# A change to a kernel

A Trainium2 kernel in Tile. Each change is traced through the code before it is run; then its result is given, and at the end why.

## The inputs

From the reference program:

~~~python
D_MODEL = 1024
BATCH = 1
SEQ = 1024
DEPTH = 2
CHUNK = 64
EPS = 1e-6
GMLP_BLOCK = 128
A_HEADS = 4
A_WIDTH = D_MODEL // 2
A_HEAD_DIM = A_WIDTH // A_HEADS
POOL_WINDOWS = (2, 4, 8, 16)
B_GROUPS = len(POOL_WINDOWS)
B_WIDTH = D_MODEL // 2
B_GROUP_DIM = B_WIDTH // B_GROUPS
AB_IN_WIDTH = 2 * A_WIDTH + B_WIDTH
AB_OUT_WIDTH = A_WIDTH + B_WIDTH
RWKV_HEAD_DIM = 64
RWKV_HEADS = D_MODEL // RWKV_HEAD_DIM
DECAY_RANK = max(32, round(1.8 * D_MODEL ** 0.5 / 32) * 32)
AAA_RANK = max(32, round(1.8 * D_MODEL ** 0.5 / 32) * 32)
MV_RANK = max(32, round(1.3 * D_MODEL ** 0.5 / 32) * 32)
GATE_RANK = max(32, round(0.6 * D_MODEL ** 0.8 / 32) * 32)
GN_EPS = 64e-5
FFN_HIDDEN = ((8 * D_MODEL // 3 + 255) // 256) * 256
N_EVEN = (DEPTH + 1) // 2
N_ODD = DEPTH // 2
kernel_name = "hybrid_gmlp_pool_rwkv7_stream_encoder"
~~~

The reference program's inputs, by name, type and shape:

~~~text
x: float32 [1, 1024, 1024]
mix_norm: float32 [2, 1024]
ffn_norm: float32 [2, 1024]
final_norm: float32 [1024]
ab_w_in: float32 [1, 1024, 1536]
ab_w_out: float32 [1, 1024, 1024]
sgu_gain: float32 [1, 512]
sgu_w_s: float32 [1, 4, 128, 128]
sgu_bias: float32 [1, 4, 128]
pool_w: float32 [1, 4, 128, 128]
pool_scale: float32 [1, 512]
rwkv_mu: float32 [1, 6, 1024]
rwkv_w_r: float32 [1, 1024, 1024]
rwkv_w_k: float32 [1, 1024, 1024]
rwkv_w_v: float32 [1, 1024, 1024]
rwkv_w_o: float32 [1, 1024, 1024]
rwkv_w0: float32 [1, 1024]
rwkv_w1: float32 [1, 1024, 64]
rwkv_w2: float32 [1, 64, 1024]
rwkv_a0: float32 [1, 1024]
rwkv_a1: float32 [1, 1024, 64]
rwkv_a2: float32 [1, 64, 1024]
rwkv_g1: float32 [1, 1024, 160]
rwkv_g2: float32 [1, 160, 1024]
rwkv_k_k: float32 [1, 1024]
rwkv_k_a: float32 [1, 1024]
rwkv_r_k: float32 [1, 16, 64]
rwkv_ln_w: float32 [1, 1024]
rwkv_ln_b: float32 [1, 1024]
rwkv_v0: float32 [0, 1024]
rwkv_v1: float32 [0, 1024, 32]
rwkv_v2: float32 [0, 32, 1024]
ffn_w_gate: float32 [2, 1024, 2816]
ffn_w_up: float32 [2, 1024, 2816]
ffn_w_down: float32 [2, 2816, 1024]
~~~

## The kernel

This version passes the check below. Parts that the changes do not touch are left out, as marked.

~~~python
import math
from contextlib import ExitStack
import concourse.bass as bass
import concourse.tile as tile
from concourse import mybir
from concourse.masks import make_identity
from concourse._compat import with_exitstack
F32 = mybir.dt.float32
F32R = mybir.dt.float32r
AF = mybir.ActivationFunctionType
ALU = mybir.AluOpType
PSUM = bass.MemoryType.PSUM
DRAM = bass.MemoryType.DRAM
P = 128
D = 1024
T = 1024
KT = D // P
HT = 512
NF = 2816 // P
EPS = 1e-6
GN_EPS = 64e-5
DEC = math.exp(-0.5)
WINS = (2, 4, 8, 16)
MD = "adadadad"
ML = "dpddpddp"
RATIO = 2.8
INV = 5
FINE = 2
LR = (5, 8)
GA = (8, 8)
B0 = (2, 2)
RATE = (0.7, 0.7)
NP0 = 5
NP1 = 2
@with_exitstack
def tile_trunk(
# ... lines 37 to 40 left out
    rwkv_w2, rwkv_a0, rwkv_a1, rwkv_a2, rwkv_g1, rwkv_g2, rwkv_k_k, rwkv_k_a, rwkv_r_k,
    rwkv_ln_w, rwkv_ln_b, ffn_w_gate, ffn_w_up, ffn_w_down, out,
):
    nc = tc.nc
    act, dve, pool, pe, sp = nc.scalar, nc.vector, nc.gpsimd, nc.tensor, nc.sync
    x = x.flatten_outer_dims()
    out = out.flatten_outer_dims()
    def open_pool(**kw):
        es = ExitStack()
        return es.enter_context(tc.tile_pool(reuse_waits="tile", **kw)), es
    def bc(ap, shape):
        return ap.to_broadcast(shape)
    const = ctx.enter_context(tc.tile_pool(name="const", bufs=1, side="left"))
    wst = ctx.enter_context(tc.tile_pool(name="wst", bufs=3, side="left"))
    dram = ctx.enter_context(tc.tile_pool(name="dram", bufs=1, space=DRAM))
    ident = const.tile([P, P], F32, name="ident")
    make_identity(nc, ident)
    ones = const.tile([P, P], F32, name="ones")
    pool.memset(ones, 1.0)
    onesd = const.tile([P, 1], F32, name="onesd")
    pool.memset(onesd, 1.0 / D)
    mhalf = const.tile([P, 16], F32, name="mhalf")
    pool.memset(mhalf, -0.5)
    C_MIX, C_FFN, C_MU, C_W0, C_A0, C_KK, C_KA, C_RK, C_LNB = 0, 16, 32, 80, 88, 96, 104, 112, 120
    vec = const.tile([P, P], F32, name="vec")
    vec2 = const.tile([P, 8], F32, name="vec2")
    omv = const.tile([P, P], F32, name="omv")
    hfv = const.tile([P, 16], F32, name="hfv")
    def col(c):
        return vec[:, c : c + 1]
    plan, raws, ready, pos = [], {}, {}, [0]
    acts, dests, splits = set(), {}, {}
    def push(key, parts, view=lambda t: t, dest=None):
        plan.append((key, parts, view, dest))
    def load_at(i):
        if i >= len(plan) or i in raws:
            return
        if plan[i][0][0] in acts and plan[i][0][0] not in dests:
            return
        raw = wst.tile([P, D], F32, tag="raw", name="raw")
        for dst, src in plan[i][1]:
            act.dma_start(dst(raw), src)
        raws[i] = raw
    def whl():
        return wst.tile([P, D], F32R, tag="whi", name="whi"), wst.tile([P, D], F32R, tag="wlo", name="wlo")
    def split_at(i):
        if i >= len(plan) or i in ready:
            return
        load_at(i)
        if i not in raws:
            return
        key, _, view, dest = plan[i]
        raw = raws[i]
        hi, lo = (dest or whl)()
        splits.get(key[0], lambda i, *t: split(*t))(key[1], view(raw), view(hi), view(lo))
        ready[i] = hi, lo
    def take(key):
        i = pos[0]
        assert plan[i][0] == key, (plan[i][0], key)
        pos[0] += 1
        split_at(i)
        load_at(i + 1)
        if i + 1 in raws:
            load_at(i + 2)
        split_at(i + 1)
        return ready.pop(i)
    def split(src, hi, lo, eng=None):
        act.activation(hi, src, AF.Copy)
        (eng or dve).tensor_tensor(out=lo, in0=src, in1=hi.bitcast(F32), op=ALU.subtract)
    def stack(los):
        def go(n, src, dst, _):
            act.activation(dst, src, AF.Copy)
            r = los[n]
            dve.tensor_tensor(out=dst[r], in0=src[r], in1=dst[r].bitcast(F32), op=ALU.subtract)
        return go
    splits["wa2"] = stack([slice(64, 128), slice(0, 64)])
    splits["g2b"] = stack([slice(32, 64)])
    def colblk(w, m, n=P):
        return [(
            lambda raw: raw.rearrange("p (k m) -> p k m", m=P)[:, :, :n],
            w[:, m : m + n].rearrange("(k p) m -> p k m", p=P),
        )]
    def rowblk(w, r0, n=P):
        return [(lambda raw: raw[:n], w[r0 : r0 + n, :])]
    def kpair(w, kp, c0):
        return [(
            lambda raw: raw.rearrange("p (k m) -> p k m", k=2),
            w[kp * 256 : (kp + 1) * 256, c0 : c0 + 512].rearrange("(k p) m -> p k m", p=P),
        )]
    def v3(t):
        return t.rearrange("p (k m) -> p k m", m=P)
    w_in, w_out_ = ab_w_in[0], ab_w_out[0]
    ORD_Z = [11, 10, 9, 8]
    for h in range(2):
        for kp in range(4):
            push(("v0", h, kp), kpair(w_in, kp, 512))
    for m in ORD_Z + [0, 1, 2, 3]:
        push(("in", m), colblk(w_in, m * P))
    for hf in range(2):
        for m in range(8):
            push(("out", hf, m), colblk(w_out_, m * P))
    GROUPS = [list(range(a, min(a + 3, 18))) for a in range(0, 18, 3)] + [[18, 19], [20, 21]]
    def ffn_events(groups):
        for gi, g in enumerate(groups):
            for f in g:
                if gi == 0 or f != g[0]:
                    yield "g", f
                yield "u", f
            if gi + 1 < len(groups):
                yield "g", groups[gi + 1][0]
            yield "d", g
    def push_ffn_event(l, h, kind, f):
        if kind == "g":
            push(("g", l, h, f), colblk(ffn_w_gate[l], f * P))
        elif kind == "u":
            push(("u", l, h, f), colblk(ffn_w_up[l], f * P))
        else:
            for ff in f:
                push(("d", l, h, ff), rowblk(ffn_w_down[l], ff * P), dest=lambda: dests["d"]())
    def push_ffn(l, h, groups=GROUPS):
        for e in ffn_events(groups):
            push_ffn_event(l, h, *e)
    def push_lowrank(h):
        for n in range(2):
            push(("wa1", h, n), [(lambda raw: raw, wa_d[n])])
    def push_gate(h):
        push(("g1", h), colblk(rwkv_g1[0], 0))
        push(("g1b", h), [
            (lambda raw, i=i: v3(raw)[:, :, i * 32 : i * 32 + 32],
             rwkv_g1[0][:, 128:160].rearrange("(k p) m -> p k m", p=P)) for i in range(3)
        ], lambda t: v3(t)[:, :, :96])
    def push_proj(h, nxt):
        push(("g2", h), rowblk(rwkv_g2[0], 0))
        push(("g2b", 0, h), [(lambda raw, i=i: raw[i * 32 : i * 32 + 32], rwkv_g2[0][128:160, :]) for i in range(3)],
             lambda t: t[:96], lambda: (wst.tile([P, D], F32R, tag="whi", name="whi"),) * 2)
        for n, w in enumerate((rwkv_w2, rwkv_a2)):
            push(("wa2", n, h), [(lambda raw, i=i: raw[i * 64 : i * 64 + 64], w[0]) for i in range(2)],
                 dest=lambda n=n: (dests["wa2"](n),) * 2)
        for m in range(8):
            push(("k", h, m), colblk(rwkv_w_k[0], m * P))
            push(("r", h, m), colblk(rwkv_w_r[0], m * P))
        pieces = push_act(*nxt)
        for cb in range(2):
            for kp in range(4):
                push(("v", h, cb, kp), kpair(rwkv_w_v[0], kp, cb * 512))
                if kp % 2:
                    next(pieces, None)
    def push_act(key, src):
        acts.add(key)
        for i in range(4):
            yield push((key, i), [(lambda raw: raw.rearrange("p (k t) -> p k t", k=2), src[:, 2 * i : 2 * i + 2, :])],
                 dest=lambda i=i: dests[key](i))
    def groups_of(first):
        rest = list(range(first, 18))
        return [[f] for f in range(first)], [rest[i : i + 3] for i in range(0, len(rest), 3)], [18, 19], [20, 21]
    n0, n1, a, b = groups_of(NP0)
    G0B = n0, n1 + [a], [b]
    n0, n1, a, b = groups_of(NP1)
    G1A = n0, n1, [a], [b]
    wa_d = [dram.tile([P, D], F32, name=f"wa_d{n}") for n in range(2)]
    y_d = [dram.tile([P, KT, HT], F32, name=f"y_d{h}") for h in range(2)]
    h_d = {(h, i): dram.tile([P, KT, HT], F32, name=f"h_d{h}{i}") for h in range(2) for i in range(2)}
    n_d = [dram.tile([P, KT, HT], F32, name=f"n_d{h}") for h in range(2)]
    def push_beside(h, events):
        for i, e in enumerate(events):
            if i == LR[h]:
                push_lowrank(h)
            if i == GA[h]:
                push_gate(h)
            e()
    def push_o(h):
        return [lambda m=m: push(("o", h, m), colblk(rwkv_w_o[0], m * P)) for m in range(8)]
    push_ffn(0, 0)
    def push_f(l, h, groups):
        return [lambda e=e: push_ffn_event(l, h, *e) for e in ffn_events(groups)]
    push_beside(0, push_f(0, 1, G0B[0]))
    push_proj(0, ("n0", n_d[0]))
    push_ffn(0, 1, G0B[1])
    list(push_act(("y", 0), y_d[0]))
    push_ffn(0, 1, G0B[2])
    push_beside(1, push_o(0) + push_f(1, 0, G1A[0]))
    push_proj(1, ("n1", n_d[1]))
    push_ffn(1, 0, G1A[1])
    list(push_act(("y", 1), y_d[1]))
    push_ffn(1, 0, G1A[2])
    for e in push_o(1):
        e()
    push_ffn(1, 0, G1A[3])
    push_ffn(1, 1)
    nt = ctx.enter_context(tc.tile_pool(name="nt", bufs=1, side="left"))
    xlp, xlp_es = open_pool(name="xl0", bufs=1, side="left")
    hb_pool, hb_es = open_pool(name="hb", bufs=1, side="left")
    actp, actp_es = open_pool(name="act0", bufs=1, side="left")
    ha_pool, ha_es = open_pool(name="ha", bufs=1, side="left")
    hB = hb_pool.tile([P, KT, HT], F32, name="hB")
    hA = ha_pool.tile([P, KT, HT], F32, name="hA")
    H = [hA, hB]
    psum = {}
    def open_psum(name, tags):
        es = ExitStack()
        pl = es.enter_context(tc.tile_pool(name=name, bufs=1, space=PSUM, reuse_waits="tile"))
        psum["pool"], psum["tags"] = pl, tags
        return es
    def pst(tag):
        t, n = psum["tags"][tag]
        return psum["pool"].tile([P, HT], F32, tag=t, bufs=n, name=t)
    def mmt():
        return pst("mm")
    def auxt():
        return pst("aux")
    DENSE = {"mm": ("mm", 5), "aux": ("aux", 3)}
    MIXED = {"mm": ("mm", 3), "aux": ("sm", 3), "sm": ("sm", 3)}
    PROJ = {"mm": ("mm", 3), "aux": ("aux", 4), "bo": ("bo", 1)}
    ps_es = open_psum("psd0", DENSE)
    def hsl(h):
        return slice(h * HT, (h + 1) * HT)
    def mm3(o, whi, wlo, xhi, xlo, first, last):
        pe.matmul(o, whi, xhi, start=first, stop=False)
        pe.matmul(o, whi, xlo, start=False, stop=False)
        pe.matmul(o, wlo, xhi, start=False, stop=last)
    def rsqrt(t):
        pool.tensor_tensor(out=t, in0=t, in1=mhalf[:, : t.shape[1]], op=ALU.pow)
    def norm_sums(h):
        acc = nt.tile([P, HT], F32, tag="nacc", bufs=1, name="nacc")
        act.activation(acc, H[h][:, 0, :], AF.Square)
        for k in range(1, KT):
            sq = nt.tile([P, HT], F32, tag="nsq", bufs=2, name="nsq")
            act.activation(sq, H[h][:, k, :], AF.Square)
            dve.tensor_tensor(out=acc, in0=acc, in1=sq, op=ALU.add)
        return acc
    def norm_bcast(acc):
        st = auxt()
        for j in range(4):
            pe.matmul(st[:, j : j + 1], acc[:, j * P : (j + 1) * P], onesd, start=True, stop=True)
        return norm_rows(st[:, 0:4])
    def norm_rows(ms, scale=1.0):
        rs = nt.tile([P, 4], F32, tag="nrs", bufs=2, name="nrs")
        dve.tensor_scalar(out=rs, in0=ms, scalar1=scale, scalar2=EPS, op0=ALU.mult, op1=ALU.add)
        rsqrt(rs)
        dg = nt.tile([P, 4, P], F32, tag="nsq", bufs=2, name="ndg")
        dve.tensor_tensor(
            out=dg, in0=bc(ident.unsqueeze(1), [P, 4, P]), in1=bc(rs.unsqueeze(2), [P, 4, P]), op=ALU.mult
        )
        b = auxt()
        pe.matmul(b, ones, dg.rearrange("p a b -> p (a b)"), start=True, stop=True)
        return b
    def norm_scale(h):
        return norm_bcast(norm_sums(h))
    def act_tiles(pool_, n=HT):
        return [pool_.tile([P, KT, n], F32R, tag=t, name=t) for t in ("ahi", "alo")]
    def norm_split(h, c0, pool_, spill=None, b=None):
        if b is None:
            b = norm_scale(h)
        hi, lo = act_tiles(pool_)
        for k in range(KT):
            hn = nt.tile([P, HT], F32, tag="nsq", bufs=2, name="hn")
            dve.scalar_tensor_tensor(
                out=hn, in0=H[h][:, k, :], scalar=col(c0 + k), in1=b, op0=ALU.mult, op1=ALU.mult
            )
            split(hn, hi[:, k, :], lo[:, k, :])
            if spill is not None:
                sp.dma_start(spill[:, k, :], hn)
        return hi, lo
    def open_act(key, pool_):
        tiles = act_tiles(pool_)
        dests[key] = lambda i: [t[:, 2 * i : 2 * i + 2, :].rearrange("p k t -> p (k t)") for t in tiles]
        return tiles
    def stream_act(key, pool_):
        tiles = open_act(key, pool_)
        for i in range(4):
            take((key, i))
        return tiles
    def dense_steps(o, whi, wlo, xhi, xlo):
        wh, wl = v3(whi), v3(wlo)
        for k in range(KT):
            mm3(o, wh[:, k, :], wl[:, k, :], xhi[:, k, :], xlo[:, k, :], k == 0, k == KT - 1)
            if k % FINE == FINE - 1 and k < KT - 1:
                yield FINE / KT
    def dense(*args):
        for _ in dense_steps(*args):
            pass
    def residual(m, h, o):
        dve.tensor_tensor(out=H[h][:, m, :], in0=H[h][:, m, :], in1=o, op=ALU.add)
    xin, xin_es = open_pool(name="xin", bufs=1, side="right")
    xss = const.tile([P, 8], F32, name="xss")
    xts = [xin.tile([P, D], F32, tag="xt", bufs=8, name="xt") for _ in range(8)]
    def load_x(h):
        for tt in range(h * 4, h * 4 + 4):
            (act if h == 0 and tt % 2 else sp).dma_start(xts[tt], x[tt * P : (tt + 1) * P, :])
    def flip(h):
        for tt in range(h * 4, h * 4 + 4):
            for q in range(2):
                o = auxt()
                for j in range(4):
                    k = q * 4 + j
                    pe.transpose(o[:, j * P : (j + 1) * P], xts[tt][:, k * P : (k + 1) * P], ident)
                dst = H[h][:, q * 4 : q * 4 + 4, (tt % 4) * P : (tt % 4 + 1) * P]
                src = o.rearrange("p (a b) -> p a b", b=P)
                if q == 0 and h == 0:
                    dve.tensor_copy(dst, src)
                else:
                    act.activation(dst, src, AF.Copy)
            sq = xin.tile([P, D], F32, tag="xsq", bufs=2, name="xsq")
            act.activation(sq, xts[tt], AF.Square, accum_out=xss[:, tt : tt + 1])
    load_x(0)
    vrow = xin.tile([P, 2 * P], F32, tag="vrow", name="vrow")
# ... lines 347 to 370 left out
    hn = []
# ... lines 372 to 374 left out
        hn.append(norm_split(h, C_MIX, (xlp, actp)[h], b=norm_rows(xss[:, h * 4 : h * 4 + 4], 1.0 / D)))
    xin_es.close()
    l0, l0_es = open_pool(name="l0", bufs=1, side="right")
    vt = [l0.tile([P, HT], F32, tag="vz", bufs=8, name="vt") for _ in range(8)]
    vss = l0.tile([P, 8], F32, name="vss")
    for h in range(2):
# ... lines 381 to 392 left out
        for j in range(4):
            act.activation(vt[h * 4 + j], ops[j], AF.Gelu)
            sq = nt.tile([P, HT], F32, tag="nsq", bufs=2, name="vsq")
# ... lines 396 to 398 left out
    for tt in range(8):
# ... lines 400 to 402 left out
    wsT = l0.tile([P, 4, P], F32, name="wsT")
    pw = l0.tile([P, 4, P], F32, name="pw")
    bsb = l0.tile([P, 4, P], F32, name="bsb")
    ws = l0.tile([P, HT], F32, tag="u", bufs=2, name="ws")
# ... lines 407 to 414 left out
    tcnt = l0.tile([P, 16], F32, name="tcnt")
# ... lines 416 to 418 left out
    mx = l0.tile([P, 4, T], F32, name="mx")
# ... lines 420 to 435 left out
    def pool_out():
        g, zq = pooled.pop(0)
        o2 = auxt()
        pe.matmul(o2, pw[:, g, :], zq, start=True, stop=True)
        act.activation(zq, o2, AF.Copy, scale=vec2[:, 4 + g : 5 + g])
    for m in ORD_Z:
        g = m - 8
        whi, wlo = take(("in", m))
        win = WINS[g]
        prev = None
        for h in range(2):
# ... lines 447 to 452 left out
            zq = l0.tile([P, HT], F32, tag="vz", bufs=8, name="zq")
            zt[g, h] = zq
            zp = l0.tile([P, 16 + HT], F32, tag="zp", bufs=3, name="zp")
# ... lines 456 to 462 left out
            while w < win:
                n = l0.tile([P, 16 + HT], F32, tag="zw", bufs=2, name="zw")
# ... lines 465 to 477 left out
    for m in range(4):
        whi, wlo = take(("in", m))
        for h in range(2):
# ... lines 481 to 484 left out
            u = l0.tile([P, HT], F32, tag="u", bufs=2, name="u")
            act.activation(u, o, AF.Gelu)
            dve.tensor_tensor(out=mx[:, m, hsl(h)], in0=mx[:, m, hsl(h)], in1=u, op=ALU.mult)
    ys = []
    for h in range(2):
        hi, lo = act_tiles((xlp, actp)[h])
        ys.append((hi, lo))
        for k in (4, 5, 6, 7, 0, 1, 2, 3):
            src = zt[k - 4, h] if k >= 4 else mx[:, k, hsl(h)]
            act.activation(hi[:, k, :], src, AF.Copy)
            dve.tensor_tensor(out=lo[:, k, :], in0=src, in1=hi[:, k, :].bitcast(F32), op=ALU.subtract)
    KORD = (4, 5, 6, 7, 0, 1, 2, 3)
    def out_steps(w, xs, h, m, kord, after=None):
        wh, wl = v3(w[0]), v3(w[1])
        o = mmt()
        for i, k in enumerate(kord):
            mm3(o, wh[:, k, :], wl[:, k, :], xs[0][:, k, :], xs[1][:, k, :], i == 0, i == KT - 1)
            if i % FINE == FINE - 1 and i < KT - 1:
                yield FINE / KT
        residual(m, h, o)
        if after is not None:
            after(m)
        yield FINE / KT
    for h in range(2):
        for m in range(KT):
            if h == 1 and m == 2:
                hnA = norm_split(0, C_FFN, xlp)
            for _ in out_steps(take(("out", h, m)), ys[h], h, m, KORD):
                pass
    l0_es.close()
    def ffn(l, h, hn, fp, groups=GROUPS, halfway=None, nd=3, after=None):
        dests["d"] = lambda: (fp.tile([P, D], F32R, tag="wdhi", bufs=nd, name="wdhi"),
                              fp.tile([P, D], F32R, tag="wdlo", bufs=nd, name="wdlo"))
        sg, hid = {}, {}
        for kind, f in ffn_events(groups):
            if kind == "g":
                wg = take(("g", l, h, f))
                o = mmt()
                yield from dense_steps(o, *wg, *hn)
                sg[f] = fp.tile([P, HT], F32, tag="sg", bufs=2, name="sg")
                act.activation(sg[f], o, AF.Silu)
                yield FINE / KT
            elif kind == "u":
                wu = take(("u", l, h, f))
                o = mmt()
                yield from dense_steps(o, *wu, *hn)
                s = sg.pop(f)
                dve.tensor_tensor(out=s, in0=s, in1=o, op=ALU.mult)
                hi = fp.tile([P, HT], F32R, tag="hidhi", bufs=nd, name="hidhi")
                lo = fp.tile([P, HT], F32R, tag="hidlo", bufs=nd, name="hidlo")
                act.activation(hi, s, AF.Copy)
                dve.tensor_tensor(out=lo, in0=s, in1=hi.bitcast(F32), op=ALU.subtract)
                hid[f] = (hi, lo)
                yield FINE / KT
            else:
                wd = {}
                for ff in f:
                    wd[ff] = take(("d", l, h, ff))
                last = halfway is not None and f == groups[-1]
                for c in range(2 if last else 1):
                    cs = slice(c * HT // 2, (c + 1) * HT // 2) if last else slice(0, HT)
                    for m in range(KT):
                        if c == 1 and m == 3:
                            halfway()
                        o = mmt()
                        ms = slice(m * P, (m + 1) * P)
                        for i, ff in enumerate(f):
                            mm3(
                                o[:, cs], wd[ff][0][:, ms], wd[ff][1][:, ms], hid[ff][0][:, cs], hid[ff][1][:, cs],
                                i == 0, i == len(f) - 1,
                            )
                        dve.tensor_tensor(out=H[h][:, m, cs], in0=H[h][:, m, cs], in1=o[:, cs], op=ALU.add)
                        if after is not None and f == groups[-1]:
                            after(m)
                        yield len(f) / 8
    def beside(h, gen, nb, parts, at=()):
        side, lowrank, gate = parts
        at = {} if not at else dict([at])
        due, done = 0.0, 0
        def step():
            nonlocal done
            next(side, None)
            done += 1
        for i in range(nb):
            if i == LR[h]:
                while done < KT:
                    step()
                lowrank()
            if i in at:
                at[i]()
            if i == GA[h]:
                while done < 2 * KT:
                    step()
                gate()
            w = 0.0
            while w < 0.999:
                w += next(gen)
                if i >= B0[h]:
                    due += RATE[h]
                    while due >= 1.0 and (done < KT or i >= LR[h]) and (done < 3 * KT or i >= GA[h]):
                        due -= 1.0
                        step()
        exhaust(gen)
        exhaust(side)
    def exhaust(gen):
        for _ in gen:
            pass
    def drive(dense_gen, side_gen=None, ratio=1.0):
        due = 0.0
        for weight in dense_gen:
            due += ratio * weight
            while side_gen is not None and due >= 1.0:
                due -= 1.0
                if next(side_gen, "end") == "end":
                    side_gen = None
        if side_gen is not None:
            for _ in side_gen:
                pass
    NCH = T // 64
    ar_d = [dram.tile([8, P, 8, 2, 64], F32, name=f"ar_d{h}") for h in range(2)]
    bk_d = [dram.tile([8, P, 8, 2, 64], F32, name=f"bk_d{h}") for h in range(2)]
    v_d = [dram.tile([HT, D], F32, name=f"v_d{h}") for h in range(2)]
    g_d = [dram.tile([P, KT, HT], F32, name=f"g_d{h}") for h in range(2)]
    xi_d = [dram.tile([2, 8, 2, 8, 32, 2, 32], F32, name=f"xi_d{h}") for h in range(2)]
    at_d = [dram.tile([2, 8, 2, 8, 32, 32], F32, name=f"at_d{h}") for h in range(2)]
    pct = const.tile([P, NCH, 8], F32, name="pct")
    bon = const.tile([P, 8, 16], F32, name="bon")
    hlast = const.tile([P, KT, 1], F32, name="hlast")
    def c64(t):
        return t.rearrange("p (c t) -> p c t", t=64)
    def dense2(o, whi, wlo, xs, n=P, between=()):
        wh, wl = v3(whi), v3(wlo)
        for k in range(KT):
            if k < len(between):
                between[k]()
            mm3(o, wh[:, k, :n], wl[:, k, :n], xs[k][0], xs[k][1], k == 0, k == KT - 1)
    def sigm(dst, th):
        pool.tensor_scalar(out=dst, in0=th, scalar1=0.5, scalar2=0.5, op0=ALU.mult, op1=ALU.add)
    def scale_wa1():
        raw = [wst.tile([P, D], F32, tag="raw", name="wa1") for _ in range(2)]
        act.dma_start(v3(raw[0])[:, :, 0:64], rwkv_w1[0].rearrange("(k p) m -> p k m", p=P))
        act.dma_start(v3(raw[0])[:, :, 64:128], rwkv_a1[0].rearrange("(k p) m -> p k m", p=P))
        for n in (0, 1):
            for j, i in enumerate((1, 4)):
                m = (omv, vec)[n][:, C_MU + 8 * i : C_MU + 8 * i + 8]
                src, dst = (v3(r)[:, :, j * 64 : j * 64 + 64] for r in (raw[0], raw[1 - n]))
                pool.tensor_tensor(out=dst, in0=src, in1=bc(m.unsqueeze(2), [P, 8, 64]), op=ALU.mult)
            sp.dma_start(wa_d[n], raw[1 - n])
    rows = [slice(0, 64), slice(64, 128)]
    def project_norm(h, np_):
        hn1 = np_.tile([P, KT, 1 + HT], F32, name="hn1")
# ... lines 636 to 647 left out
    def project_gate(h, hn1, kp, xlp, ring):
        xlow = act_tiles(xlp, 1 + HT)
        keep = {}
        def tile_of(tag):
            keep[tag] = kp.tile([P, HT], F32R, tag=tag, name=tag)
            return keep[tag]
        def split_steps():
            for k in range(KT):
                split(hn1[:, k, :], xlow[0][:, k, :], xlow[1][:, k, :], pool if k % 2 else dve)
                yield
        def lowrank():
            ws = [take(("wa1", h, n)) for n in range(2)]
            o = mmt()
            for k in range(KT):
                for n, (wh, wl) in enumerate(ws):
                    sl = slice(1 - n, 1 - n + HT)
                    xh, xl = (x[:, k, sl] for x in xlow)
                    mm3(o, v3(wh)[:, k, :], v3(wl)[:, k, :], xh, xl, k == 0 and n == 0, k == KT - 1 and n == 1)
            t = nt.tile([P, HT], F32, tag="nsq", bufs=2, name="low")
            act.activation(t[0:64], o[0:64], AF.Tanh)
            act.activation(t[64:128], o[64:128], AF.Copy)
            lo = tile_of("twlo")
            for n, tag in enumerate(("tw", "ta")):
                hi = tile_of(tag)
                for r in rows:
                    act.activation(hi[r], t[rows[n]], AF.Copy)
                r = rows[n]
                dve.tensor_tensor(out=lo[r], in0=t[r], in1=hi[r].bitcast(F32), op=ALU.subtract)
        xs = []
        def gate():
            for nm, n in (("g1", P), ("g1b", 96)):
                wg = take((nm, h))
                o = mmt()
                dense2(o[:n], *wg, xs, n)
                t = nt.tile([P, HT], F32, tag="nsq", bufs=2, name="gt")
                act.activation(t[:n], o[:n], AF.Tanh, scale=0.5)
                sigm(t[:n], t[:n])
                if n == P:
                    split(t, tile_of("ghi"), tile_of("glo"))
                else:
                    stack([slice(64, 96)])(0, t[:n], tile_of("gst")[:n], None)
        def side():
            yield from split_steps()
            yield from mix_steps(hn1, 5, xs, ring_tiles(ring))
            xr = act_tiles(xlp, 1 + HT)
            yield from mix_steps(hn1, 0, keep["xr"], lambda k: [x[:, k, 0:HT] for x in xr])
            yield from mix_steps(hn1, 2, keep["xk"], ring_tiles(ring))
        keep["xr"], keep["xk"] = [], []
        return (side(), lowrank, gate), keep
    def ring_tiles(ring):
        return lambda k: [ring.tile([P, HT], F32R, tag=tag, bufs=8, name=tag) for tag in ("xhi", "xlo")]
    def mix_steps(hn1, i, res, tiles):
        for k in range(KT):
            c = C_MU + 8 * i + k
            t = nt.tile([P, HT], F32, tag="nsq", bufs=2, name="mixn")
# ... lines 703 to 715 left out
    def project(h, hn1, ring, keep, before_v):
        ep, ep_es = open_pool(name=f"ep{h}", bufs=1, side="right")
        xr, xk = keep["xr"], keep["xk"]
        def tmp(tag, bufs=1, shape=None, dt=F32):
            return ep.tile(shape or [P, HT], dt, tag=tag, bufs=bufs, name=tag)
# ... lines 721 to 768 left out
        def bonus(p, kt, j):
            pe.matmul(
                bo[:, j * 16 + 2 * p : j * 16 + 2 * p + 2], kt[:, j * P : (j + 1) * P], ind2, start=True, stop=True
            )
        inv = []
        def late(p, ar, bk, kt):
            iat = interact(p, ar, bk)
            if iat is not None:
                inv.append(invert(h, p - 3, iat, tmp))
        def invert_on(n):
            while inv and n:
                n -= 1
                if next(inv[0], "end") == "end":
                    inv.pop(0)
# ... lines 783 to 817 left out
            def norms(j):
                pe.matmul(n2[:, 2 * j : 2 * j + 2], sq[:, j * P : (j + 1) * P], ind2, start=True, stop=True)
                if j == 3:
                    dve.tensor_scalar(out=rn, in0=n2[:, 0:8], scalar1=1e-24, scalar2=None, op0=ALU.max)
                    rsqrt(rn)
# ... lines 823 to 906 left out
    W = {}
    def b8(t):
        return bc(t.unsqueeze(1), [P, 8, 64])
    gm = const.tile([P, P], F32, name="gm")
# ... lines 911 to 917 left out
    state_d = const.tile([P, 8, 64], F32, name="state_d")
    pool.memset(state_d, 0.0)
    yps = {}
    def recur(h, wp):
        def wt(tag, bufs, shape):
            return wp.tile(shape, F32, tag=tag, bufs=bufs, name=tag)
        def smt():
            return pst("sm").rearrange("p (a b) -> p a b", b=64)
# ... lines 926 to 928 left out
        S = [state_d]
        def prod(lhs, rhs):
            o = smt()
            for p in range(8):
                for r in range(2):
                    pe.matmul(o[rows[r], p, :], lhs(r, p), rhs(r, p), start=True, stop=True)
            return o
# ... lines 936 to 1008 left out
        def chain(c):
# ... lines 1010 to 1012 left out
            Q = wt("Q", 1, [P, 8, 64])
# ... lines 1014 to 1033 left out
            if c % 2 == 0:
                ypair[0] = psum["pool"].tile([P, 2, 8, 64], F32, tag="y", bufs=1, name="yp")
# ... lines 1036 to 1043 left out
            yield
        def post(jj):
            yp = ypair[0]
            j = h * 4 + jj
# ... lines 1048 to 1077 left out
            yf, vf = (t.rearrange("t p r d -> t (p r d)") for t in (ysb, vch))
            for q, eng in enumerate((dve, pool)):
                hs = slice(q * HT, (q + 1) * HT)
                eng.tensor_tensor(out=yf[:, hs], in0=yf[:, hs], in1=lnw[:, hs], op=ALU.mult)
                eng.tensor_tensor(out=yf[:, hs], in0=yf[:, hs], in1=vf[:, hs], op=ALU.add)
            yield
            yield
            for q in range(2):
                o = pst("sm").rearrange("p (a b) -> p a b", b=P)
                for i in range(4):
                    pe.transpose(o[:, i, :], yf[:, (q * 4 + i) * P : (q * 4 + i + 1) * P], ident)
                for i in range(4):
                    m = q * 4 + i
                    dve.scalar_tensor_tensor(
                        out=gch[:, m, :], in0=o[:, i, :], scalar=col(C_LNB + m), in1=gch[:, m, :],
                        op0=ALU.add, op1=ALU.mult,
                    )
                yield
            sp.dma_start(y_d[h][:, :, jj * P : (jj + 1) * P], gch)
        yield from prep(0)
        for c in range(8):
            yield from chain(c)
            if c < 7:
                yield from prep(c + 1)
            if c % 2 == 1:
                yield from post(c // 2)
    def out_proj(h, ys, after=None):
        for m in range(KT):
            yield from out_steps(take(("o", h, m)), ys, h, m, range(KT), after)
    def final(h, js=range(4)):
        for j in js:
            tt = h * 4 + j
            os_ = []
            ss = nt.tile([P, 2], F32, tag="fss", bufs=2, name="fss")
            for q in range(2):
                o = auxt()
                os_.append(o)
                for jj in range(4):
                    pe.transpose(o[:, jj * P : (jj + 1) * P], H[h][:, q * 4 + jj, j * P : (j + 1) * P], ident)
                sq = nt.tile([P, HT], F32, tag="nsq", bufs=2, name="fsq")
                act.activation(sq, o, AF.Square, accum_out=ss[:, q : q + 1])
            dve.tensor_tensor(out=ss[:, 0:1], in0=ss[:, 0:1], in1=ss[:, 1:2], op=ALU.add)
            dve.tensor_scalar(
                out=ss[:, 0:1], in0=ss[:, 0:1], scalar1=1.0 / D, scalar2=EPS, op0=ALU.mult, op1=ALU.add
            )
            rsqrt(ss[:, 0:1])
            ot = wst.tile([P, D], F32, tag="raw", name="ot")
            for q in range(2):
                cs = slice(q * 512, (q + 1) * 512)
                dve.scalar_tensor_tensor(
                    out=ot[:, cs], in0=os_[q], scalar=ss[:, 0:1], in1=fgb[:, cs], op0=ALU.mult, op1=ALU.mult
                )
            sp.dma_start(out[tt * P : (tt + 1) * P, :], ot)
    def reload(pool_, h, src):
        H[h] = pool_.tile([P, KT, HT], F32, tag="h", name="h")
        sp.dma_start(H[h], src)
    def with_reload(pool_, h, src, side):
        H[h] = pool_.tile([P, KT, HT], F32, tag="h", name="h")
        k = 0
        for _ in side:
            if k < KT:
                sp.dma_start(H[h][:, k : k + 2, :], src[:, k : k + 2, :])
                k += 2
            yield
    np_, np_es = open_pool(name="np0", bufs=1, side="right")
    f, f_es = open_pool(name="ffn0", bufs=1, side="right")
    hnB = []
    def early_work():
        for _ in range(12):
            yield
        scale_wa1()
        for _ in range(4):
            yield
        hnB.extend(norm_split(1, C_FFN, actp, n_d[0]))
        yield
    drive(ffn(0, 0, hnA, f), early_work())
    f_es.close()
    hn1 = project_norm(0, np_)
    sp.dma_start(h_d[0, 0], H[0])
    ha_es.close()
    kp, kp_es = open_pool(name="keep0", bufs=1, side="right")
    ring, ring_es = open_pool(name="ring0", bufs=1, side="right")
    f, f_es = open_pool(name="ffn0b", bufs=1, side="right")
    parts, keep = project_gate(0, hn1, kp, xlp, ring)
    spill_b = lambda m: sp.dma_start(h_d[1, 0][:, m, :], H[1][:, m, :])
    beside(0, ffn(0, 1, hnB, f, G0B[0], nd=1, after=spill_b), 3 * NP0, parts)
    for e in (f_es, actp_es, hb_es, ps_es):
        e.close()
    def early(key, name, es):
        def go():
            es.close()
            a, nxt["a_es"] = open_pool(name=name, bufs=1, side="left")
            nxt["a"], nxt["hn"] = a, open_act(key, a)
        return go
    nxt = {}
    ps_es = open_psum("psp0", PROJ)
    project(0, hn1, ring, keep, early("n0", "act1", xlp_es))
    for e in (ring_es, kp_es, np_es):
        e.close()
    ps_es.close()
    ps_es = open_psum("psm0", MIXED)
    hb_pool, hb_es = open_pool(name="hb1", bufs=1, side="left")
    wp, wp_es = open_pool(name="wp0", bufs=1, side="left")
    f, f_es = open_pool(name="ffn1", bufs=1, side="right")
    drive(ffn(0, 1, nxt["hn"], f, G0B[1]), with_reload(hb_pool, 1, h_d[1, 0], recur(0, wp)), RATIO)
    wp_es.close()
    y, y_es = open_pool(name="y0", bufs=1, side="left")
    ys = stream_act(("y", 0), y)
    drive(ffn(0, 1, nxt["hn"], f, G0B[2]))
    f_es.close()
    ps_es.close()
    np_, np_es = open_pool(name="np1", bufs=1, side="right")
    kp, kp_es = open_pool(name="keep1", bufs=1, side="right")
    ring, ring_es = open_pool(name="ring1", bufs=1, side="right")
    ps_es = open_psum("psd1", DENSE)
    hn1 = project_norm(1, np_)
    sp.dma_start(h_d[1, 1], H[1])
    reload(hb_pool, 0, h_d[0, 0])
    f, f_es = open_pool(name="ffn1b", bufs=1, side="right")
    parts, keep = project_gate(1, hn1, kp, nxt["a"], ring)
    sums = nt.tile([P, HT], F32, tag="nacc", bufs=1, name="nacc")
    hnA = []
    def sums_a(m):
        sq = sums if m == 0 else nt.tile([P, HT], F32, tag="nsq", bufs=2, name="nsq")
        act.activation(sq, H[0][:, m, :], AF.Square)
        if m:
            dve.tensor_tensor(out=sums, in0=sums, in1=sq, op=ALU.add)
    spill_a = lambda m: sp.dma_start(h_d[0, 1][:, m, :], H[0][:, m, :])
    def blocks():
        yield from out_proj(0, ys, sums_a)
        yield from ffn(1, 0, hnA, f, G1A[0], nd=1, after=spill_a)
    def norm_a():
        hnA.extend(norm_split(0, C_FFN + 8, y, n_d[1], norm_bcast(sums)))
    beside(1, blocks(), 8 + 3 * NP1, parts, (8, norm_a))
    for e in (f_es, y_es, hb_es, ps_es):
        e.close()
    ps_es = open_psum("psp1", PROJ)
    project(1, hn1, ring, keep, early("n1", "act2", nxt["a_es"]))
    for e in (ring_es, kp_es, np_es):
        e.close()
    ps_es.close()
    ps_es = open_psum("psm1", MIXED)
    hp, hp_es = open_pool(name="ha2", bufs=1, side="left")
    wp, wp_es = open_pool(name="wp1", bufs=1, side="left")
    f, f_es = open_pool(name="ffn2", bufs=1, side="right")
    hnA = nxt["hn"]
    drive(ffn(1, 0, hnA, f, G1A[1]), with_reload(hp, 0, h_d[0, 1], recur(1, wp)), RATIO)
    wp_es.close()
    ps_es.close()
    ps_es = open_psum("psd2", DENSE)
    b, b_es = open_pool(name="act3", bufs=1, side="left")
    hb_pool, hb_es = open_pool(name="hb2", bufs=1, side="left")
    fgb_pool, fgb_es = open_pool(name="fgb", bufs=1, side="left")
    fgb = fgb_pool.tile([P, D], F32, name="fgb")
    act.dma_start(fgb, final_norm.partition_broadcast(P))
    reload(hb_pool, 1, h_d[1, 1])
    ys = stream_act(("y", 1), b)
    drive(ffn(1, 0, hnA, f, G1A[2]))
    exhaust(out_proj(1, ys))
    hnB = norm_split(1, C_FFN + 8, b)
    drive(ffn(1, 0, hnA, f, G1A[3]))
    final(0)
    drive(ffn(1, 1, hnB, f, halfway=lambda: final(1, (0, 1))))
    final(1, (2, 3))
    for e in (fgb_es, hb_es, b_es, hp_es, nxt["a_es"], f_es, ps_es):
        e.close()
_INS = [
    "x", "mix_norm", "ffn_norm", "final_norm", "ab_w_in", "ab_w_out", "sgu_gain", "sgu_w_s", "sgu_bias",
    "pool_w", "pool_scale", "rwkv_mu", "rwkv_w_r", "rwkv_w_k", "rwkv_w_v", "rwkv_w_o", "rwkv_w0", "rwkv_w1",
    "rwkv_w2", "rwkv_a0", "rwkv_a1", "rwkv_a2", "rwkv_g1", "rwkv_g2", "rwkv_k_k", "rwkv_k_a", "rwkv_r_k",
    "rwkv_ln_w", "rwkv_ln_b", "ffn_w_gate", "ffn_w_up", "ffn_w_down",
]
_OUTS = [((1, 1024, 1024), "float32")]
def kernel(**inputs):
    import numpy as _np
    import concourse.bacc as _bacc
    import concourse.tile as _tile
    from concourse import mybir as _mybir
    from concourse.bass_utils import run_bass_kernel_spmd as _run
    nc = _bacc.Bacc("TRN2", target_bir_lowering=False, num_devices=1)
    arrays, args = {}, []
    for name in _INS:
        a = _np.ascontiguousarray(inputs[name])
        arrays[f"in_{name}_dram"] = a
        args.append(nc.dram_tensor(f"in_{name}_dram", a.shape, _mybir.dt.from_np(a.dtype), kind="ExternalInput").ap())
    for i, (shape, dtype) in enumerate(_OUTS):
        dt = _mybir.dt.from_np(_np.dtype(dtype))
        args.append(nc.dram_tensor(f"out_{i}_dram", shape, dt, kind="ExternalOutput").ap())
# ... lines 1266 to 1270 left out
~~~

## The check

Each version is built for the chip and then run in the instruction-level simulator with its race detector on. The run must end, and the outputs must be finite and agree with the reference within bounds. A version can fail by a data race, a semaphore race, a deadlock, NaN or inf, wrong values, a read of memory that it has not written, or a refusal by the build. The simulator fills memory that was never written with NaN and refuses most reads of bytes that still belong to an earlier tile. Tile gives a tile its slot at its first write; tiles of one tag take their slots in the order in which the code first writes them, while other ready work may be reordered; a deadlock over slots is found when the kernel is built.

## Change 1, to the kernel above

~~~diff
--- before.py
+++ after.py
@@ -22,15 +22,15 @@
 DEC = math.exp(-0.5)
 WINS = (2, 4, 8, 16)
 MD = "adadadad"
-ML = "dpddpddp"
-RATIO = 2.8
+ML = "dpdpdpdp"
+RATIO = (2.6, 2.6)
 INV = 5
 FINE = 2
 LR = (5, 8)
 GA = (8, 8)
 B0 = (2, 2)
-RATE = (0.7, 0.7)
-NP0 = 5
+RATE = (1.0, 1.0)
+NP0 = 4
 NP1 = 2
 @with_exitstack
 def tile_trunk(
@@ -149,6 +149,8 @@
             if gi + 1 < len(groups):
                 yield "g", groups[gi + 1][0]
             yield "d", g
+    def weights_of(groups):
+        return [len(f) if kind == "d" else 1 for kind, f in ffn_events(groups)]
     def push_ffn_event(l, h, kind, f):
         if kind == "g":
             push(("g", l, h, f), colblk(ffn_w_gate[l], f * P))
@@ -156,9 +158,11 @@
             push(("u", l, h, f), colblk(ffn_w_up[l], f * P))
         else:
             for ff in f:
-                push(("d", l, h, ff), rowblk(ffn_w_down[l], ff * P), dest=lambda: dests["d"]())
-    def push_ffn(l, h, groups=GROUPS):
+                push(("d", l, h, ff), rowblk(ffn_w_down[l], ff * P), dest=whl if len(f) < 3 else lambda: dests["d"]())
+    def push_ffn(l, h, groups=GROUPS, before_d=None):
         for e in ffn_events(groups):
+            if before_d is not None and e == ("d", groups[-1]):
+                before_d()
             push_ffn_event(l, h, *e)
     def push_lowrank(h):
         for n in range(2):
@@ -192,7 +196,7 @@
                  dest=lambda i=i: dests[key](i))
     def groups_of(first):
         rest = list(range(first, 18))
-        return [[f] for f in range(first)], [rest[i : i + 3] for i in range(0, len(rest), 3)], [18, 19], [20, 21]
+        return [[f, f + 1] for f in range(0, first, 2)], [rest[i : i + 3] for i in range(0, len(rest), 3)], [18, 19], [20, 21]
     n0, n1, a, b = groups_of(NP0)
     G0B = n0, n1 + [a], [b]
     n0, n1, a, b = groups_of(NP1)
@@ -216,13 +220,11 @@
     push_beside(0, push_f(0, 1, G0B[0]))
     push_proj(0, ("n0", n_d[0]))
     push_ffn(0, 1, G0B[1])
-    list(push_act(("y", 0), y_d[0]))
-    push_ffn(0, 1, G0B[2])
+    push_ffn(0, 1, G0B[2], lambda: list(push_act(("y", 0), y_d[0])))
     push_beside(1, push_o(0) + push_f(1, 0, G1A[0]))
     push_proj(1, ("n1", n_d[1]))
     push_ffn(1, 0, G1A[1])
-    list(push_act(("y", 1), y_d[1]))
-    push_ffn(1, 0, G1A[2])
+    push_ffn(1, 0, G1A[2], lambda: list(push_act(("y", 1), y_d[1])))
     for e in push_o(1):
         e()
     push_ffn(1, 0, G1A[3])
@@ -305,11 +307,9 @@
         tiles = act_tiles(pool_)
         dests[key] = lambda i: [t[:, 2 * i : 2 * i + 2, :].rearrange("p k t -> p (k t)") for t in tiles]
         return tiles
-    def stream_act(key, pool_):
-        tiles = open_act(key, pool_)
+    def take_act(key):
         for i in range(4):
             take((key, i))
-        return tiles
     def dense_steps(o, whi, wlo, xhi, xlo):
         wh, wl = v3(whi), v3(wlo)
         for k in range(KT):
@@ -512,11 +512,15 @@
             for _ in out_steps(take(("out", h, m)), ys[h], h, m, KORD):
                 pass
     l0_es.close()
-    def ffn(l, h, hn, fp, groups=GROUPS, halfway=None, nd=3, after=None):
+    def ffn(l, h, hn, fp, groups=GROUPS, last=False, nd=3, after=None, before_d=None):
         dests["d"] = lambda: (fp.tile([P, D], F32R, tag="wdhi", bufs=nd, name="wdhi"),
                               fp.tile([P, D], F32R, tag="wdlo", bufs=nd, name="wdlo"))
-        sg, hid = {}, {}
+        sg, hid, turned = {}, {}, []
         for kind, f in ffn_events(groups):
+            if last and f in groups[-1] and len(turned) < 4 and (kind, f) != ("g", groups[-1][0]):
+                turned.append(turn(h, len(turned)))
+                if f == groups[-1][-1]:
+                    turned += [turn(h, j) for j in range(len(turned), 4)] if kind == "u" else []
             if kind == "g":
                 wg = take(("g", l, h, f))
                 o = mmt()
@@ -537,27 +541,24 @@
                 hid[f] = (hi, lo)
                 yield FINE / KT
             else:
+                if before_d is not None and f == groups[-1]:
+                    before_d()
                 wd = {}
                 for ff in f:
                     wd[ff] = take(("d", l, h, ff))
-                last = halfway is not None and f == groups[-1]
-                for c in range(2 if last else 1):
-                    cs = slice(c * HT // 2, (c + 1) * HT // 2) if last else slice(0, HT)
-                    for m in range(KT):
-                        if c == 1 and m == 3:
-                            halfway()
-                        o = mmt()
-                        ms = slice(m * P, (m + 1) * P)
-                        for i, ff in enumerate(f):
-                            mm3(
-                                o[:, cs], wd[ff][0][:, ms], wd[ff][1][:, ms], hid[ff][0][:, cs], hid[ff][1][:, cs],
-                                i == 0, i == len(f) - 1,
-                            )
-                        dve.tensor_tensor(out=H[h][:, m, cs], in0=H[h][:, m, cs], in1=o[:, cs], op=ALU.add)
-                        if after is not None and f == groups[-1]:
-                            after(m)
-                        yield len(f) / 8
-    def beside(h, gen, nb, parts, at=()):
+                if last and f == groups[-1]:
+                    yield from final_down(h, f, wd, hid, turned)
+                    continue
+                for m in range(KT):
+                    o = mmt()
+                    ms = slice(m * P, (m + 1) * P)
+                    for i, ff in enumerate(f):
+                        mm3(o, wd[ff][0][:, ms], wd[ff][1][:, ms], *hid[ff], i == 0, i == len(f) - 1)
+                    residual(m, h, o)
+                    if after is not None and f == groups[-1]:
+                        after(m)
+                    yield len(f) / 8
+    def beside(h, gen, weights, parts, at=()):
         side, lowrank, gate = parts
         at = {} if not at else dict([at])
         due, done = 0.0, 0
@@ -565,7 +566,7 @@
             nonlocal done
             next(side, None)
             done += 1
-        for i in range(nb):
+        for i, weight in enumerate(weights):
             if i == LR[h]:
                 while done < KT:
                     step()
@@ -577,11 +578,11 @@
                     step()
                 gate()
             w = 0.0
-            while w < 0.999:
+            while w < weight - 0.001:
                 w += next(gen)
                 if i >= B0[h]:
                     due += RATE[h]
-                    while due >= 1.0 and (done < KT or i >= LR[h]) and (done < 3 * KT or i >= GA[h]):
+                    while due >= 1.0 and (done < 2 * KT or i >= LR[h]) and (done < 3 * KT or i >= GA[h]):
                         due -= 1.0
                         step()
         exhaust(gen)
@@ -1104,30 +1105,45 @@
     def out_proj(h, ys, after=None):
         for m in range(KT):
             yield from out_steps(take(("o", h, m)), ys, h, m, range(KT), after)
-    def final(h, js=range(4)):
-        for j in js:
-            tt = h * 4 + j
-            os_ = []
+    def turn(h, j):
+        t = fin_pool.tile([P, D], F32, tag="turn", bufs=4, name="turn")
+        for q in range(2):
+            o = auxt()
+            for jj in range(4):
+                pe.transpose(o[:, jj * P : (jj + 1) * P], H[h][:, q * 4 + jj, j * P : (j + 1) * P], ident)
+            act.activation(t[:, q * HT : (q + 1) * HT], o, AF.Copy)
+        return t
+    def final_down(h, fs, wd, hid, turned):
+        for j in range(4):
+            js = slice(j * P, (j + 1) * P)
+            t = turned[j]
             ss = nt.tile([P, 2], F32, tag="fss", bufs=2, name="fss")
+            os_ = [mmt(), mmt()]
+            for i, f in enumerate(fs):
+                (xh, xl), (wh, wl) = hid[f], wd[f]
+                for q in range(2):
+                    qs = slice(q * HT, (q + 1) * HT)
+                    first, end = i == 0, i == len(fs) - 1
+                    pe.matmul(os_[q], xh[:, js], wh[:, qs], start=first, stop=False)
+                    pe.matmul(os_[q], xh[:, js], wl[:, qs], start=False, stop=False)
+                    pe.matmul(os_[q], xl[:, js], wh[:, qs], start=False, stop=end)
             for q in range(2):
-                o = auxt()
-                os_.append(o)
-                for jj in range(4):
-                    pe.transpose(o[:, jj * P : (jj + 1) * P], H[h][:, q * 4 + jj, j * P : (j + 1) * P], ident)
+                qs = slice(q * HT, (q + 1) * HT)
+                dve.tensor_tensor(out=t[:, qs], in0=t[:, qs], in1=os_[q], op=ALU.add)
                 sq = nt.tile([P, HT], F32, tag="nsq", bufs=2, name="fsq")
-                act.activation(sq, o, AF.Square, accum_out=ss[:, q : q + 1])
+                act.activation(sq, t[:, qs], AF.Square, accum_out=ss[:, q : q + 1])
             dve.tensor_tensor(out=ss[:, 0:1], in0=ss[:, 0:1], in1=ss[:, 1:2], op=ALU.add)
             dve.tensor_scalar(
                 out=ss[:, 0:1], in0=ss[:, 0:1], scalar1=1.0 / D, scalar2=EPS, op0=ALU.mult, op1=ALU.add
             )
             rsqrt(ss[:, 0:1])
-            ot = wst.tile([P, D], F32, tag="raw", name="ot")
             for q in range(2):
-                cs = slice(q * 512, (q + 1) * 512)
+                qs = slice(q * HT, (q + 1) * HT)
                 dve.scalar_tensor_tensor(
-                    out=ot[:, cs], in0=os_[q], scalar=ss[:, 0:1], in1=fgb[:, cs], op0=ALU.mult, op1=ALU.mult
+                    out=t[:, qs], in0=t[:, qs], scalar=ss[:, 0:1], in1=fgb[:, qs], op0=ALU.mult, op1=ALU.mult
                 )
-            sp.dma_start(out[tt * P : (tt + 1) * P, :], ot)
+                (sp, act)[q].dma_start(out[(h * 4 + j) * P : (h * 4 + j + 1) * P, qs], t[:, qs])
+            yield len(fs) / 4
     def reload(pool_, h, src):
         H[h] = pool_.tile([P, KT, HT], F32, tag="h", name="h")
         sp.dma_start(H[h], src)
@@ -1160,7 +1176,7 @@
     f, f_es = open_pool(name="ffn0b", bufs=1, side="right")
     parts, keep = project_gate(0, hn1, kp, xlp, ring)
     spill_b = lambda m: sp.dma_start(h_d[1, 0][:, m, :], H[1][:, m, :])
-    beside(0, ffn(0, 1, hnB, f, G0B[0], nd=1, after=spill_b), 3 * NP0, parts)
+    beside(0, ffn(0, 1, hnB, f, G0B[0], nd=2, after=spill_b), weights_of(G0B[0]), parts)
     for e in (f_es, actp_es, hb_es, ps_es):
         e.close()
     def early(key, name, es):
@@ -1179,11 +1195,11 @@
     hb_pool, hb_es = open_pool(name="hb1", bufs=1, side="left")
     wp, wp_es = open_pool(name="wp0", bufs=1, side="left")
     f, f_es = open_pool(name="ffn1", bufs=1, side="right")
-    drive(ffn(0, 1, nxt["hn"], f, G0B[1]), with_reload(hb_pool, 1, h_d[1, 0], recur(0, wp)), RATIO)
+    drive(ffn(0, 1, nxt["hn"], f, G0B[1]), with_reload(hb_pool, 1, h_d[1, 0], recur(0, wp)), RATIO[0])
     wp_es.close()
     y, y_es = open_pool(name="y0", bufs=1, side="left")
-    ys = stream_act(("y", 0), y)
-    drive(ffn(0, 1, nxt["hn"], f, G0B[2]))
+    ys = open_act(("y", 0), y)
+    drive(ffn(0, 1, nxt["hn"], f, G0B[2], before_d=lambda: take_act(("y", 0))))
     f_es.close()
     ps_es.close()
     np_, np_es = open_pool(name="np1", bufs=1, side="right")
@@ -1205,10 +1221,10 @@
     spill_a = lambda m: sp.dma_start(h_d[0, 1][:, m, :], H[0][:, m, :])
     def blocks():
         yield from out_proj(0, ys, sums_a)
-        yield from ffn(1, 0, hnA, f, G1A[0], nd=1, after=spill_a)
+        yield from ffn(1, 0, hnA, f, G1A[0], nd=2, after=spill_a)
     def norm_a():
         hnA.extend(norm_split(0, C_FFN + 8, y, n_d[1], norm_bcast(sums)))
-    beside(1, blocks(), 8 + 3 * NP1, parts, (8, norm_a))
+    beside(1, blocks(), [1] * 8 + weights_of(G1A[0]), parts, (8, norm_a))
     for e in (f_es, y_es, hb_es, ps_es):
         e.close()
     ps_es = open_psum("psp1", PROJ)
@@ -1221,25 +1237,23 @@
     wp, wp_es = open_pool(name="wp1", bufs=1, side="left")
     f, f_es = open_pool(name="ffn2", bufs=1, side="right")
     hnA = nxt["hn"]
-    drive(ffn(1, 0, hnA, f, G1A[1]), with_reload(hp, 0, h_d[0, 1], recur(1, wp)), RATIO)
+    drive(ffn(1, 0, hnA, f, G1A[1]), with_reload(hp, 0, h_d[0, 1], recur(1, wp)), RATIO[1])
     wp_es.close()
     ps_es.close()
     ps_es = open_psum("psd2", DENSE)
     b, b_es = open_pool(name="act3", bufs=1, side="left")
     hb_pool, hb_es = open_pool(name="hb2", bufs=1, side="left")
-    fgb_pool, fgb_es = open_pool(name="fgb", bufs=1, side="left")
-    fgb = fgb_pool.tile([P, D], F32, name="fgb")
+    fin_pool, fin_es = open_pool(name="fin", bufs=1, side="left")
+    fgb = fin_pool.tile([P, D], F32, name="fgb")
     act.dma_start(fgb, final_norm.partition_broadcast(P))
     reload(hb_pool, 1, h_d[1, 1])
-    ys = stream_act(("y", 1), b)
-    drive(ffn(1, 0, hnA, f, G1A[2]))
+    ys = open_act(("y", 1), b)
+    drive(ffn(1, 0, hnA, f, G1A[2], before_d=lambda: take_act(("y", 1))))
     exhaust(out_proj(1, ys))
     hnB = norm_split(1, C_FFN + 8, b)
-    drive(ffn(1, 0, hnA, f, G1A[3]))
-    final(0)
-    drive(ffn(1, 1, hnB, f, halfway=lambda: final(1, (0, 1))))
-    final(1, (2, 3))
-    for e in (fgb_es, hb_es, b_es, hp_es, nxt["a_es"], f_es, ps_es):
+    drive(ffn(1, 0, hnA, f, G1A[3], last=True))
+    drive(ffn(1, 1, hnB, f, last=True))
+    for e in (fin_es, hb_es, b_es, hp_es, nxt["a_es"], f_es, ps_es):
         e.close()
 _INS = [
     "x", "mix_norm", "ffn_norm", "final_norm", "ab_w_in", "ab_w_out", "sgu_gain", "sgu_w_s", "sgu_bias",
~~~

### Trace

1. Hunks in order.
- Constants: `ML`, `RATIO` (now a pair), `RATE`, `NP0` 5 to 4.
- `weights_of`: counts per FFN event.
- `push_ffn_event`: down weights of groups shorter than 3 go to `whl`, tags `whi`/`wlo`, 3 slots each.
- `push_ffn(before_d)`: the `("y",h)` entries move to just before the last "d".
- `groups_of`: first part now in pairs.
- `take_act` replaces `stream_act`.
- `ffn`: `last`, `turned`, `before_d`; the `halfway` split goes.
- `beside`: weights per event; the gate on `done` rises from KT to 2*KT before `LR`.
- `turn`/`final_down` replace `final`: tag `turn` (4 slots), `mm` and `aux` banks, output DMAs on SP and ACT.
- Callers: `nd=2`, `fin` pool, `RATIO[0]`/`RATIO[1]`.

2. Does the plan still match the takes in `beside(0)`? `groups_of(4)` gives [0,1],[2,3], then [4..6],[7..9],[10..12],[13..15],[16,17]. `ffn_events` of the first part yields g0,u0,g1,u1,g2,d01,u2,g3,u3,d23: ten events. `push_beside` inserts wa1 at index 5 and the gate at 8. `weights_of` gives 1,1,1,1,1,2,1,1,1,2. A "g" yields three times 0.25 plus 0.25, which is 1; d01 yields eight times 2/8, which is 2. `while w < weight - 0.001` therefore stops exactly at the event's last yield, before the next `take`. The assert in `take` holds.

3. `beside(1)`: `out_proj` yields 8 events of 1, then G1A[0] = [[0,1]] yields g0,u0,g1,u1,d01. The list is `[1] * 8 + [1,1,1,1,2]`, 13 entries, and `push_o(0) + push_f(...)` has 13 too. At index 8 `norm_a` fills `hnA` before the generator resumes into `ffn`, whose `*hn` is read only when the first dense starts. Pairing closes.

4. Can three `whi` slots hold the new down weights? At index 5, `lowrank` takes wa1 0 and wa1 1, and the second take splits d0: three tiles live. `take(d0)` then splits d1 into the slot of wa1 0, whose matmuls `lowrank` has already emitted. `take(d1)` splits u2 into the slot of wa1 1. The d matmuls then run with d0, d1, u2 resident. At d23 the residents are d2, d3 and `g2`. No slot waits on an instruction emitted later than its writer. For triples, `dests["d"]` still supplies three `wdhi`/`wdlo` slots.

5. Does `nd=2` suffice for `hid`? hid[0] and hid[1] are written at u0 and u1; g2 needs only `sg`; d01 reads both; u2 reuses a slot after that. Yes. In the pools with `nd=3` groups never exceed three.

6. Is `xlow` overwritten before `lowrank` reads it? `xr = act_tiles(xlp, 1 + HT)` takes the same `ahi`/`alo` slots. `side()` spends 8 nexts on `split_steps` and 8 on the first mix; the 17th reaches `xr`. The condition `(done < 2 * KT or i >= LR[h])` stops at 16 until `i` reaches `LR`, where `lowrank()` is emitted first. The body of `mix_steps` is partly left out, including its yields and use of `ML`; the unchanged `while done < 2 * KT` before `gate()` already uses eight steps per mix. The third ring fill, reusing the 8 `xhi` slots, stays behind `done < 3 * KT or i >= GA[h]`, after the gate's reads. Closed by those two guards.

7. Is y read before it exists? G0B[2] is [[20,21]]: plan g20,u20,g21,u21,y0..y3,d20,d21. `open_act(("y", 0), y)` sets `dests` before this `ffn` starts, so `take(u21)` may prefetch y0. All stores into `y_d[0]` were emitted by `recur`, which `drive` exhausts first. `before_d()` then takes four pieces, matching `push_ffn`'s `e == ("d", groups[-1])`. Each piece fills two of the eight k slices in both tiles. The second half, G1A[2] = [[18,19]], is alike, with `out_proj(1, ys)` afterwards.

8. Is H reloaded before its residual under ratio 2.6? Each dense step adds 0.65, so the side first advances at the second yield and sets `H[h]`; four of its yields load all eight slices. The first "d" follows seven dense events of four yields. Closed.

9. Does `turned` hold four complete tiles? For [[20,21]], g20 is excluded; u20 appends 0; g21 appends 1; u21 appends 2, then `range(3, 4)` appends 3. At "d", `f` is a list and not in the list of integers. In `ffn(1, 1)`, g20 precedes d[18,19], and the exclusion keeps it from turning an incomplete H; u20 comes after. For H[0], G1A[2] finished earlier, and `out_proj(1)` touches H[1] only. Each tile is written in both halves.

10. `final_down` operands: `xh[:, js]` is [128 hidden, 128 tokens] and `wh[:, qs]` [128 hidden, 512], so the result is [tokens, 512], one bank. The Trainium skill's PSUM page states that a first-matmul flag clears the bits of the whole bank; here the two interleaved groups own separate `mm` tiles, so neither clears the other's. Per q there are 6 matmuls, with start on the first and stop on the last. The product is the transposed form of the former one, added to transposed H. The add has one PSUM input. Square sums cover 1024 columns in two accumulators, then 1/D, EPS, power, `fgb`. Rows `(h*4+j)*P` cover all 1024.

11. Are the four `turn` slots reusable by h=1? Their last h=0 readers are the two output DMAs per tile, which depend on earlier work only; the Tile dependency releases the slot after both. `aux` has 3 banks, `mm` 5, in total 8. ACT issues one output DMA behind a DVE write that depends on earlier ACT squares only: no cycle.

12. Does the extra 16 KiB fit in the last phase? wst 36864, nt 6272, act2 32768, ha2 16384, act3 32768, hb2 16384, fin 4096+16384, ffn2 24576+4096+12288: 202880. Visible const tiles, rounded to 32 bytes, add 5888: 208768, of about 212,800. Some lines are left out, so the margin of about 4,000 needs a bound. The earlier `beside(1)` phase held the same const, wst and nt (49024), act1 32832, hb1 16384, y0 32768, np1 16416, keep1 12288, ring1 32768, ffn1b 16384: 208864, more than this 208768, and it was built. The new `ffn1b` is 12288, so that phase shrinks.

13. Names: `fin_pool` and `fgb` are closure names bound before the first `turn` call; `final` and `stream_act` have no remaining printed caller; both printed `RATIO` uses are indexed.

14. Nothing found leads to a failure. The riskiest new access is `turn` reading H before the last down projection, closed by the `("g", groups[-1][0])` exclusion; SBUF at the end is bounded by the earlier `beside(1)` phase. The remaining doubt is in left-out lines. The forecast is that the version passes.

Verdict before the run: it passes the check (chance of passing: 88 in 100).

### Result

The version passed the check.

## Why change 1 passed

A near version deadlocked:

~~~text
DeadlockException: Deadlock detected!
Tile hidhi_4547 (needed by I-4549, InstActivation from kernel.py::537) is waiting for a slot of tag 'hidhi' (without tag= or offset=, a tile's tag is its name) of pool 'ffn0b' (bufs=1); all of that tag's slots are held by hidhi_4470.
Tile mm_4738 (needed by I-4739, InstMatmult from kernel.py::260) is waiting for a slot of tag 'mm' (without tag= or offset=, a tile's tag is its name) of pool 'psd0' (bufs=5); all of that tag's slots are held by mm_4677, mm_4692, mm_4700, mm_4715, mm_4730.
[cut]
~~~

From that version to this one (the hunks that bear on the fault; 12 others are left out):

~~~diff
--- before.py
+++ after.py
@@ -1163,5 +1177,5 @@
     parts, keep = project_gate(0, hn1, kp, xlp, ring)
     spill_b = lambda m: sp.dma_start(h_d[1, 0][:, m, :], H[1][:, m, :])
-    beside(0, ffn(0, 1, hnB, f, G0B[0], nd=1, after=spill_b), weights_of(G0B[0]), parts)
+    beside(0, ffn(0, 1, hnB, f, G0B[0], nd=2, after=spill_b), weights_of(G0B[0]), parts)
     for e in (f_es, actp_es, hb_es, ps_es):
         e.close()
@@ -1208,5 +1222,5 @@
     def blocks():
         yield from out_proj(0, ys, sums_a)
-        yield from ffn(1, 0, hnA, f, G1A[0], nd=1, after=spill_a)
+        yield from ffn(1, 0, hnA, f, G1A[0], nd=2, after=spill_a)
     def norm_a():
         hnA.extend(norm_split(0, C_FFN + 8, y, n_d[1], norm_bcast(sums)))
~~~

The easiest place to break is the pair [0, 1] in `beside(0)`. `u0` and `u1` each write `hidhi`/`hidlo`, and `*hid[ff]` reads both pairs only in the down step. So both must be resident at once. The passing version gives them two slots through `nd=2`, because `hi = fp.tile([P, HT], F32R, tag="hidhi", bufs=nd, name="hidhi")` takes its count from `nd`.

The near version kept `nd=1` while groups already ran in pairs. The message names it: `hidhi_4547`, in pool `ffn0b` (bufs=1), waits for the slot held by `hidhi_4470`. The first tile cannot be released before the down matmuls of all eight outputs; the sixth output needs an `mm` slot, and the five held `mm` tiles cannot be finished without the second pair: a cycle by the code's reads and the slot rule. The `mm_4738` wait, with five `mm` tiles held, is a link of it.

The same change in `blocks()` serves [0, 1] in `ffn1b`; with `nd=1` there, the same cycle is likely (not run). The down weights need no matching slots: `dest=whl if len(f) < 3` takes them from the three-slot `whi`/`wlo`. Triples keep the default `nd=3`. The build found the cycle, so no program existed.

On a chip. No chip run of this version is shown, and a pass in the simulator leaves that open.

The trace in hindsight. The forecast was right. Step 5 decided it: two `hid` pairs live until d01, two slots.

False: step 6, "third ring fill": `ring_tiles(ring)` is passed to two of the three mixes, so it is the second fill and the third mix. Its guard, `done < 3 * KT or i >= GA[h]`, is right. Step 11, "earlier ACT squares only": that DVE write also needs Pool's power in `rsqrt`, the PE sums in `t` and the `fgb` load; all are earlier, so no cycle follows.

The sums 202880, 208768 and 208864 recount. Step 6 rested on left-out `mix_steps` lines; the pass settles it for the build and the simulator.

To carry over. When a change enlarges the group whose tiles are all read by one later step, check that every tag written once per member and held until that step has at least as many slots as the group has members.
